# A change to a kernel

A Trainium2 kernel in raw Bass. Each change is traced through the code before it is run; then its result is given, and at the end why.

## The inputs

From the reference program:

~~~python
D_MODEL = 1024
BATCH = 1
SEQ = 1024
DEPTH = 2
DEC_BATCH = 8
DEC_SEQ = 1
PAST_LEN = 8192
PAGE_SIZE = 128
N_EVEN = (DEPTH + 1) // 2
N_ODD = DEPTH // 2
CHUNK = 64
EPS = 1e-6
NEG = -1e30
A_HEADS = 4
A_DK = 128
A_DV = 128
CONV_W = 4
A_QK = A_HEADS * A_DK
A_V = A_HEADS * A_DV
A_CONV_CH = 2 * A_QK + A_V
B_HEADS = 4
B_DK = 128
B_DV = 128
B_QK = B_HEADS * B_DK
B_V = B_HEADS * B_DV
ROPE_BASE = 10000.0
IN_A = A_CONV_CH + 2 * A_HEADS + A_V + 2 * B_QK + 2 * B_V
MIX_A = A_V + B_V
C_HEADS = 4
C_DK = 128
C_DV = 256
C_QK = C_HEADS * C_DK
C_V = C_HEADS * C_DV
IN_C = 2 * C_QK + 2 * C_V + 2 * C_HEADS
D_FF = 4 * D_MODEL
kernel_name = 'hybrid_gdn_retention_mlstm_step'
~~~

The reference program's inputs, by name, type and shape:

~~~text
x_prompt: float32 [1, 1024, 1024]
x_sample: float32 [8, 1, 1024]
state_conv_a: float32 [1, 8, 3, 1536]
state_delta_a: float32 [1, 8, 4, 128, 128]
state_ret_b: float32 [1, 8, 4, 128, 128]
state_mlstm_C: float32 [1, 8, 4, 128, 256]
state_mlstm_n: float32 [1, 8, 4, 128]
state_mlstm_m: float32 [1, 8, 4]
norm_mix_a: float32 [1, 1024]
w_in_a: float32 [1, 1024, 4104]
w_conv_a: float32 [1, 4, 1536]
a_log: float32 [1, 4]
dt_bias: float32 [1, 4]
gdn_gain: float32 [1, 128]
ret_gain: float32 [1, 128]
w_out_a: float32 [1, 1024, 1024]
norm_mix_c: float32 [1, 1024]
w_in_c: float32 [1, 1024, 3080]
b_gate_c: float32 [1, 8]
mlstm_gain: float32 [1, 256]
w_out_c: float32 [1, 1024, 1024]
norm_ffn: float32 [2, 1024]
w_up: float32 [2, 1024, 4096]
w_down: float32 [2, 4096, 1024]
final_gain: float32 [1024]
~~~

## The kernel

This version passes the check below. Parts that the changes do not touch are left out, as marked.

~~~python
from contextlib import ExitStack, contextmanager
import numpy as np
import concourse.bass as bass
from concourse import mybir
ALU = mybir.AluOpType
ACT = mybir.ActivationFunctionType
F32 = mybir.dt.float32
F32R = mybir.dt.float32r
P = 128
D_MODEL = 1024
SEQ = 1024
NB = 8
TOK = SEQ + NB
NT = 3
TT = TOK // NT
KC = D_MODEL // P
HEADS = 4
DK = 128
C = 128
NC_ = SEQ // C
# ... lines 21 to 28 left out
T_AB = 1
T_OUTA = T_AB + 2 * HEADS * 4
T_MLP0 = T_OUTA + KC
T_GC = T_MLP0 + GROUPS * 2 * KC
T_C = T_GC + 1
# ... lines 34 to 45 stand in the diff
V_CONV = 48
V_M0 = V_CONV + 48
V_N0 = V_M0 + NB
V_HIST = V_N0 + HEADS * NB
V_ALL = V_HIST + 12 * 3 * NB
K_ID, K_ONE, K_CAUS = 0, P, 2 * P
# ... lines 52 to 54 left out
class Tally:
    def __init__(self, eng, step):
        self.eng, self.step = eng, step
        self.n, self.names, self.last = {}, {}, None
# ... lines 59 to 64 left out
    def made(self, sem):
        key = sem.name
        self.n[key] = self.n.get(key, 0) + 1
        self.last = (sem, key)
        self.at = self._value(key)
        return sem, 1
    def stepped(self):
        return self.made(self.step)
    def settle(self):
        self.eng.wait_ge(self.last[0], self.at)
    def awaited(self, sem, by=1):
        key = "w " + sem.name
        self.n[key] = self.n.get(key, 0) + by
        return sem, self._value(key)
# ... lines 79 to 91 left out
def build(nc, io):
    with ExitStack() as ctx:
        def sem(name):
            return ctx.enter_context(nc.semaphore(name))
        base = (nc.sbuf_base + 31) // 32 * 32
        cursor = [base]
        def place(name, shape, dtype=F32, at=None):
            size = int(np.prod(shape[1:])) * 4
            if at is None:
                at = cursor[0]
                cursor[0] += (size + 31) // 32 * 32
            return nc.alloc_sbuf_tensor_at(name, list(shape), dtype, offset=at)
        R = TOK * 4
# ... lines 105 to 113 left out
        H = place("h", [P, KC, TOK])
        MIX = place("mix", [P, KC, TOK], at=h_at)
        extra = cursor[0]
        SSQ = place("ssq", [P, TOK])
        SQT = place("sq_third", [P, TOK])
        consts = place("consts", [P, K_ALL])
        vec = place("vec", [P, V_ALL])
        rbc = place("rbc", [P, TOK])
# ... lines 122 to 128 stand in the diff
        samp = place("sample_qkv", [P, 4 * NB])
        kq = place("kq_sample", [P, NB, 2])
        krow = place("k_rows", [NB, P])
        vrow = place("v_rows", [NB, 2 * P])
        eps = place("eps", [P, 4])
# ... lines 134 to 144 left out
        rows_a = place("gate_rows_a", [P, TOK], at=h_at + 7 * R)
        rows_c = place("gate_rows_c", [P, TOK], at=h_at + 7 * R)
        ident, ones, causal = (consts[:, k:k + P] for k in (K_ID, K_ONE, K_CAUS))
        PJ = ctx.enter_context(nc.psum_tensor("proj", [P, NT, 512], F32))
        MB = [ctx.enter_context(nc.psum_tensor(f"bank{b}", [P, 512], F32)) for b in range(5)]
        w_loaded = [sem("w_loaded0"), sem("w_loaded1")]
        w_hi_done, w_split = sem("w_hi_done"), sem("w_split")
# ... lines 152 to 158 stand in the diff
        setup_done = sem("setup_done")
        to_act, to_dve, to_pe = sem("to_act"), sem("to_dve"), sem("to_pe")
        act_to_pe = sem("act_to_pe")
        y_done = sem("y_done")
        full = {r: [sem(f"full_{r}{b}") for b in range(5)] for r in ("dve", "act")}
        drained = {r: [sem(f"drained_{r}{b}") for b in range(5)] for r in ("dve", "act")}
        def third(a, tt):
            return a[:, tt * TT:(tt + 1) * TT]
        def chunk(a, c, n=1):
            return a[:, c * C:(c + n) * C]
# ... lines 169 to 172 left out
        def cut(a, n):
            return a.rearrange("p (n m) -> p n m", n=n)
        XR = {"mix0": 24, "xg1": 48, "hid0": 72, "xg2": 168, "mix1": 192, "xg3": 216, "hid1": 240}
        block = ctx.enter_context(nc.Block())
        @block.sync
        def _(sp):
            for t in range(2):
                sp.dma_start(raw[t][:], io["w_all"][t]).then_inc(w_loaded[t], 16)
            with sp.Fori(0, TILES // 2 - 1) as i:
                for s in range(2):
                    sp.wait_ge(w_split, 2 * i + s + 1)
                    sp.dma_start(raw[s][:], io["w_all"][2 * i + 2 + s]).then_inc(w_loaded[s], 16)
        @block.gpsimd
        def _(pool):
            def split(s, loads, done, free):
# ... lines 188 to 190 left out
                nc.gpsimd.tensor_tensor(w_hi[s][:], raw[s][:], rep(ones, KC), ALU.mult).then_inc(w_hi_done, 1)
                pool.wait_ge(w_hi_done, done)
                nc.gpsimd.tensor_tensor(w_lo[s][:], raw[s][:], w_hi[s][:].bitcast(F32),
                                        ALU.subtract).then_inc(w_split, 1)
            pool.wait_ge(consts_in, 32)
# ... lines 196 to 201 left out
        def _(pe):
            n = Tally(pe, None)
            owner = [None] * 5
            def claim(b, reader):
                if owner[b]:
                    pe.wait_ge(drained[owner[b]][b], n.n["f" + owner[b] + str(b)])
                owner[b] = reader
            def publish(ins, b):
                key = "f" + owner[b] + str(b)
                n.n[key] = n.n.get(key, 0) + 1
                ins.then_inc(full[owner[b]][b], 1)
# ... lines 213 to 215 left out
            def tile_steps(t, slot, X, ready=None, first=False):
                hi, lo = X
                pe.wait_ge(w_split, t + 1)
                for tt in range(NT):
                    if not first:
                        pe.wait_ge(proj_drained, 3 * t + tt - 2)
                    for k in range(KC):
                        if ready is not None:
                            pe.wait_ge(x_ready, ready + 3 * k + tt + 1)
                        for j, (w, x) in enumerate(((w_hi, hi), (w_hi, lo), (w_lo, hi))):
                            last = nc.tensor.matmul(PJ[:, tt, 0:TT], w[slot][:, k, :],
# ... lines 227 to 229 left out
                        if k == KC - 1:
                            last.then_inc(proj_full, 1)
                        yield
            def norm_finish(number):
                pe.wait_ge(ssq_added, 21 * (number + 1))
                for tt in range(NT):
                    claim(tt, "act")
                    publish(nc.tensor.matmul(MB[tt][:, 0:TT], ones, third(SSQ, tt), start=True, stop=True), tt)
            def over_partitions(lhs, src, reader):
                for tt in range(NT):
                    claim(tt, reader)
                    publish(nc.tensor.matmul(MB[tt][:, 0:TT], lhs, third(src, tt), start=True, stop=True), tt)
            def per_chunk(b, reader, half, f):
                claim(b, reader)
                for q in range(4):
                    last = f(MB[b][:, q * C:(q + 1) * C], 4 * half + q)
                publish(last, b)
            def turned(b, reader, src, half):
                per_chunk(b, reader, half, lambda o, c: nc.tensor.transpose(o, chunk(src, c), ident))
            def mm(o, l, r, start=True, stop=True):
                return nc.tensor.matmul(o, l, r, start=start, stop=stop)
            def sel(row, rows):
                return consts[0:rows, K_ID + row:K_ID + row + 1].broadcast_to([rows, P])
            def sample_outer(values):
                pe.wait_ge(*n.awaited(to_pe))
                claim(4, "dve")
                nc.tensor.transpose(MB[4][0:NB, 0:P], small[:, 0:NB], ident)
                for j, v in enumerate(values):
                    last = nc.tensor.transpose(MB[4][0:NB, (j + 1) * P:(j + 2) * P], v, ident)
# ... lines 259 to 266 stand in the diff
                    for x in (10, 12):
                        yield "norm"
                        pe.wait_ge(*n.awaited(act_to_pe))
                        over_partitions(ones, s[x], "act")
                else:
# ... lines 272 to 276 left out
                pe.wait_ge(*n.awaited(to_pe))
# ... lines 278 to 286 left out
                if delta:
                    LT, Pm, Dm, E = s[12], s[11], s[14], s[15]
                    for lv in range(LEVELS):
                        for half in range(2):
                            yield "level"
                            pe.wait_ge(*n.awaited(to_pe))
                            per_chunk(half, "dve", half,
                                      lambda o, c: mm(o, chunk(LT, c), chunk(Dm, c) if lv else ident))
                        for half in range(2):
                            yield "level"
                            pe.wait_ge(*n.awaited(to_pe))
# ... lines 298 to 301 left out
                Kd, V, qg, QKT = s[16], s[17], s[10], s[13]
                yield "scan"
                pe.wait_ge(*n.awaited(to_pe))
                for c in range(NC_):
                    if c:
                        yield "state"
                        pe.wait_ge(*n.awaited(to_pe))
# ... lines 309 to 313 left out
                    if delta:
                        yield "residual"
                        pe.wait_ge(*n.awaited(to_pe))
# ... lines 317 to 319 left out
                        pe.wait_ge(*n.awaited(to_pe))
# ... lines 321 to 325 left out
                pe.wait_ge(*n.awaited(to_pe))
# ... lines 327 to 334 left out
                pe.wait_ge(*n.awaited(to_pe))
                for half in range(2):
                    claim(half, "dve")
                    publish(mm(MB[half][:], krow[0:NB, :], s[13][0:NB, half * 512:(half + 1) * 512]), half)
                yield "output"
                pe.wait_ge(*n.awaited(act_to_pe))
                over_partitions(ones, s[12], "act")
# ... lines 342 to 350 stand in the diff
                yield "operands"
                pe.wait_ge(*n.awaited(to_pe))
                for half in range(2):
                    turned(half, "dve", k, half)
# ... lines 355 to 360 left out
                Kd, V0, V1, qw, QKW = s[16], s[17], s[13], s[10], s[11]
                yield "scan"
                pe.wait_ge(*n.awaited(to_pe))
                for c in range(NC_):
# ... lines 365 to 378 stand in the diff
                claim(4, "dve")
                for b in range(NB):
                    for j in range(2):
                        mm(MB[4][:, j * NB + b:j * NB + b + 1], ss_c[:, b, j * P:(j + 1) * P], samp[:, b:b + 1])
# ... lines 383 to 386 left out
                for j in range(2):
                    yield "outer"
                    pe.wait_ge(*n.awaited(to_pe))
                    for half in range(2):
                        claim(half, "dve")
                        publish(mm(MB[half][:], krow[0:NB, :], s[11][0:NB, half * 512:(half + 1) * 512]), half)
                yield "output"
                pe.wait_ge(*n.awaited(act_to_pe))
                for tt in range(NT):
# ... lines 396 to 407 stand in the diff
                for k in range(KC):
# ... lines 409 to 415 stand in the diff
                    claim(half, "dve")
                    for q in range(4):
                        last = nc.tensor.transpose(MB[half][:, q * count:(q + 1) * count],
                                                   rows[0:count, (4 * half + q) * C:(4 * half + q + 1) * C],
                                                   consts[0:count, K_ID:K_ID + count])
                    publish(last, half)
            def projections(t0, count, X):
                for t in range(t0, t0 + count):
                    yield from tile_steps(t, t % 2, X)
            def weave(mixer, following, fill):
# ... lines 426 to 428 left out
                for _ in following:
                    pass
            XA, XB = ops
            pe.wait_ge(setup_done, 1)
# ... lines 433 to 441 stand in the diff
                weave(mixer, following, DELTA_FILL if u < HEADS else RETENTION_FILL)
# ... lines 443 to 460 stand in the diff
            tt_, ts_, stt = nc.vector.tensor_tensor, nc.vector.tensor_scalar, nc.vector.scalar_tensor_tensor
            def take(b):
                v.wait_ge(*n.awaited(full["dve"][b]))
                return MB[b]
            def done(b):
                return n.made(drained["dve"][b])
            def step(ins):
                ins.then_inc(*n.stepped())
                n.settle()
            def tell(sem):
                n.settle()
                v.sem_inc(*n.made(sem))
            def drain(t, tt, f):
                v.wait_ge(proj_full, 3 * t + tt + 1)
                f(PJ[:, tt, 0:TT], tt).then_inc(proj_drained, 1)
            def vcol(k):
                return vec[:, k:k + 1]
            def norm_chunk(c, tt, number, gain, X):
                hh = H[:, c, tt * TT:(tt + 1) * TT]
                if X is not None:
                    hi, lo = (x[:, c, tt * TT:(tt + 1) * TT] for x in X)
                    step(ts_(hi, hh, vcol(gain + c), None, ALU.mult))
                    stt(lo, hh, vcol(gain + c), hi.bitcast(F32), ALU.mult, ALU.subtract).then_inc(x_ready, 1)
                v.wait_ge(*n.awaited(sq_made))
                if c:
                    tt_(third(SSQ, tt), third(SSQ, tt), third(SQT, tt), ALU.add).then_inc(ssq_added, 1)
                    v.wait_ge(ssq_added, 21 * number + 3 * (c - 1) + tt + 1)
# ... lines 488 to 498 left out
            def projections(s, t0, u, count):
                order = (3, 0, 1, 2) if count == 4 else (4, 5, 2, 3, 0, 1)
                for j in range(count):
                    yield from project_steps(t0 + count * u + j, s[order[j]], QSCALE if (count, order[j]) == (6, 1) else None)
# ... lines 503 to 512 left out
            def residual(t0, c, number, gain, X, reload=False, wait=True):
                if reload:
                    v.wait_ge(h_in[c], 16 * reload)
                for tt in range(NT):
                    hh = H[:, c, tt * TT:(tt + 1) * TT]
                    drain(t0 + c, tt, lambda ps, tt: tt_(hh, hh, ps, ALU.add))
                    v.wait_ge(proj_drained, 3 * (t0 + c) + tt + 1)
                    norm_chunk(c, tt, number, gain, X)
# ... lines 521 to 530 left out
            def mixer_ab(s, h, delta, unit):
                def gate():
                    v.wait_ge(*n.awaited(to_dve))
                    step(stt(MIX[:, unit, :], s[16][:], 1.0, s[3][:], ALU.add, ALU.mult))
                def conv(x):
                    blk = x * HEADS + h
                    src, dst = s[x], s[4 + x]
# ... lines 538 to 551 left out
                if delta:
# ... lines 553 to 558 left out
                    for c in range(NC_):
                        last = ts_(chunk(s[11], c), chunk(s[7], c), gcol[:, c, h:h + 1], 0.0, ALU.subtract, ALU.min)
# ... lines 561 to 672 left out
                sm = [small[:, j * NB:(j + 1) * NB] for j in range(12)]
# ... lines 674 to 679 left out
                nc.vector.tensor_copy(sm[0], ks).then_inc(*done(4))
# ... lines 681 to 692 left out
                tt_(OT[:, SEQ:TOK] if not delta else sm[7], sm[2], sm[3], ALU.add).then_inc(*n.made(to_pe))
# ... lines 694 to 696 left out
                nc.vector.tensor_copy(vrow[:, 0:P], ps[0:NB, P:2 * P]).then_inc(*done(4))
# ... lines 698 to 709 left out
                for half in range(2):
                    ps = take(half)
                    x = s[9][:, half * 512:(half + 1) * 512]
                    tt_(x, x, ps[:], ALU.add).then_inc(*done(half))
                tell(to_act)
                yield "output"
                v.wait_ge(*n.awaited(to_dve))
# ... lines 717 to 719 left out
            def mixer_c(s, h):
                q, k = s[0], s[1]
                for tt in range(NT):
                    ps = take(tt)
                    nc.vector.tensor_copy(third(s[12], tt), ps[:, 0:TT]).then_inc(*done(tt))
                n.settle()
# ... lines 726 to 731 stand in the diff
                nc.vector.tensor_copy(samp[:, 0:NB], q[:, SEQ:TOK])
                for j in range(3):
                    nc.vector.tensor_copy(samp[:, (j + 1) * NB:(j + 2) * NB], s[j + 1][:, SEQ:TOK])
                step(ts_(MIX[:, 2 * h, :], s[16][:], 1.0, None, ALU.add))
                yield "gate 0"
                v.wait_ge(*n.awaited(to_dve))
# ... lines 738 to 740 left out
                tt_(s[10][:], q[:], s[6][:], ALU.mult).then_inc(*n.made(to_pe))
                yield "operands"
                for half in range(2):
                    ps = take(half)
                    tt_(cut(chunk(s[16], 4 * half, 4), 4), cut(ps[:], 4),
                        cut(chunk(s[11], 4 * half, 4), 4)[:, :, C - 1:C].broadcast_to([P, 4, C]), ALU.mult).then_inc(*done(half))
                for half in range(2):
                    ps = take(2 + half)
                    nc.vector.tensor_copy(chunk(s[17], 4 * half, 4), ps[:]).then_inc(*done(2 + half))
                for half in range(2):
                    b = (4, 0)[half]
                    ps = take(b)
                    nc.vector.tensor_copy(chunk(s[13], 4 * half, 4), ps[:]).then_inc(*done(b))
                n.settle()
                for half in range(2):
                    ps = take(1 + half)
                    x = chunk(s[11], 4 * half, 4)
                    tt_(x, ps[:], x, ALU.mult).then_inc(*done(1 + half))
                n.settle()
                nc.vector.memset(S[:], 0.0).then_inc(*n.made(to_pe))
# ... lines 761 to 771 stand in the diff
                step(tt_(sm[1], n0, qs, ALU.mult))
                tt_(sm[0], qs, ks, ALU.mult).then_inc(*n.made(to_pe))
                yield "sample"
                ps = take(4)
                step(nc.vector.tensor_copy(small[:, 4 * NB:8 * NB], ps[:, 0:4 * NB]))
                tt_(sm[0], ks, sm[8], ALU.mult).then_inc(*done(4))
                tell(to_pe)
# ... lines 779 to 791 stand in the diff
                step(nc.vector.tensor_copy(krow[:], ps[0:NB, 0:P]))
                nc.vector.tensor_copy(vrow[:], ps[0:NB, P:3 * P]).then_inc(*done(4))
                n.settle()
                v.wait_ge(state_in, n.awaited(state_in, 16)[1])
                step(tt_(ss_c[:], ss_c[:], spread(ws, 2 * P), ALU.mult))
                for j in range(2):
# ... lines 798 to 800 left out
                    for half in range(2):
                        ps = take(half)
                        x = ss_c[:, 4 * half:4 * half + 4, j * P:(j + 1) * P]
                        tt_(x, x, cut(ps[:], 4), ALU.add).then_inc(*done(half))
# ... lines 805 to 814 stand in the diff
                    x = s[(12, 14)[j]]
                    step(stt(x[:], x[:], vcol(V_ML + j), s[10][:], ALU.mult, ALU.mult))
                    step(tt_(MIX[:, 2 * h + j, :], MIX[:, 2 * h + j, :], x[:], ALU.mult))
                v.wait_ge(stored, n.awaited(stored, 64)[1])
            def mlp(t0, X, Y, number, gain, Xn):
                def up(t, c):
                    for tt in range(NT):
                        drain(t, tt, lambda ps, tt: tt_(T_third[:], ps, third(rbc, tt), ALU.mult))
                        v.wait_ge(proj_drained, 3 * t + tt + 1)
                        step(stt(U_third[:], T_third[:], 0.0, T_third[:], ALU.max, ALU.mult))
                        hi, lo = (y[:, c, tt * TT:(tt + 1) * TT] for y in Y)
                        step(nc.vector.tensor_copy(hi, U_third[:]))
                        tt_(lo, U_third[:], hi.bitcast(F32), ALU.subtract).then_inc(x_ready, 1)
                v.wait_ge(*n.awaited(rbc_ready))
                with n.loop(GROUPS - 1, {dve_step.name: 2 * NT * KC}) as g:
                    for c in range(KC):
                        up(t0 + 16 * g + c, c)
                    for c in range(KC):
                        for tt in range(NT):
                            hh = H[:, c, tt * TT:(tt + 1) * TT]
                            drain(t0 + 16 * g + 8 + c, tt, lambda ps, tt: tt_(hh, hh, ps, ALU.add))
                t1 = t0 + 16 * (GROUPS - 1)
                for c in range(KC):
                    up(t1 + c, c)
                v.wait_ge(x_ready, XR["hid0" if number == 2 else "hid1"] + 24 * GROUPS)
                for c in range(KC):
                    residual(t1 + 8, c, number, gain, Xn)
            XA, XB = ops
            nc.vector.memset(eps[:, 0:1], EPS)
            nc.vector.memset(eps[:, 1:2], 1.0)
            v.wait_ge(consts_in, 32)
# ... lines 846 to 853 stand in the diff
            step(nc.vector.memset(rows_a[0:36, :], 0.0))
            v.wait_ge(*n.awaited(rbc_ready))
            for tt in range(NT):
                v.wait_ge(proj_full, tt + 1)
                step(tt_(s[12][0:HEADS, tt * TT:(tt + 1) * TT], PJ[0:HEADS, tt, 0:TT], rbc[0:HEADS, tt * TT:(tt + 1) * TT], ALU.mult))
# ... lines 859 to 874 stand in the diff
            n.settle()
            tell(to_act)
# ... lines 877 to 884 stand in the diff
                following = projections(s, T_AB, u + 1, 4) if u < 2 * HEADS - 1 else iter(())
# ... lines 886 to 892 stand in the diff
            v.wait_ge(h_spilled, 16 * KC)
            step(nc.vector.memset(rows_c[0:100, :], 0.0))
            I, F, B, Mr = (s[j][0:HEADS, :] for j in (12, 13, 14, 15))
            for tt in range(NT):
                v.wait_ge(proj_full, 3 * T_GC + tt + 1)
                step(tt_(I[:, tt * TT:(tt + 1) * TT], PJ[0:HEADS, tt, 0:TT], rbc[0:HEADS, tt * TT:(tt + 1) * TT], ALU.mult))
# ... lines 899 to 917 stand in the diff
            tt_(rows_c[32:36, SEQ:TOK], r1[:, SEQ:TOK], m0, ALU.add)
            ts_(rows_c[64:68, :], Mr, -1.0, None, ALU.mult)
# ... lines 920 to 933 stand in the diff
                following = projections(s, T_C, u + 1, 6) if u < HEADS - 1 else iter(())
# ... lines 935 to 941 stand in the diff
                stt(H[:, c, :], H[:, c, :], vcol(V_GAIN["final"] + c), rbc[:], ALU.mult, ALU.mult).then_inc(y_done, 1)
        @block.scalar
        def _(a):
            n = Tally(a, act_step)
            act = nc.scalar.activation
            LNEXP = "natural_log_exp_and_others"
            def take(b):
                a.wait_ge(*n.awaited(full["act"][b]))
                return MB[b]
            def done(b):
                return n.made(drained["act"][b])
            def step(ins):
                ins.then_inc(*n.stepped())
                n.settle()
            def tell(sem):
                n.settle()
                a.sem_inc(*n.made(sem))
            def rsqrt_of_banks(dst, scale, sig):
                for tt in range(NT):
                    ps = take(tt)
                    act(third(dst, tt), ps[:, 0:TT], ACT.Ln, bias=eps[:, 0:1], scale=scale).then_inc(*done(tt))
                n.settle()
                act(dst[:], dst[:], ACT.Exp, scale=-0.5).then_inc(*n.made(sig))
            def squares(c, tt, number):
                hh = H[:, c, tt * TT:(tt + 1) * TT]
                if c >= 2:
                    a.wait_ge(ssq_added, 21 * number + 3 * (c - 2) + tt + 1)
                act(third(SQT if c else SSQ, tt), hh, ACT.Square).then_inc(sq_made, 1)
            def norm_of(t0, number, after=None):
                for c in range(KC):
                    for tt in range(NT):
                        a.wait_ge(proj_drained, 3 * (t0 + c) + tt + 1)
                        squares(c, tt, number)
                    if after:
                        after(c)
                rsqrt_of_banks(rbc, 1.0 / D_MODEL, rbc_ready)
            def store(dst, src):
                a.dma_start(dst, src).then_inc(stored, 16)
# ... lines 980 to 996 stand in the diff
                    act(s[12][:], s[5][:], ACT.Tanh).then_inc(*n.made(to_dve))
                    a.wait_ge(*n.awaited(to_act))
                    act(s[12][:], s[5][:], ACT.Square).then_inc(*n.made(act_to_pe))
                    a.wait_ge(*n.awaited(to_act))
                    act(s[13][:], s[6][:], ACT.Tanh).then_inc(*n.made(to_dve))
# ... lines 1002 to 1005 left out
                else:
                    for x in range(2):
                        rot = s[(12, 14)[x]]
                        act(rot[0:64, :], s[x][64:128, :], ACT.Copy)
                        act(rot[64:128, :], s[x][0:64, :], ACT.Copy).then_inc(*n.made(to_dve))
                    OT = s[11]
                for c in range(NC_):
                    ps = take(2)
                    act(chunk(OT, c), ps[:, 0:C], ACT.Copy).then_inc(*done(2))
                n.settle()
                a.wait_ge(*n.awaited(to_act))
                store(io["s_state_a" if delta else "s_state_b"][h], s[9][:, 0:NB * P])
                store(io["p_state_a" if delta else "p_state_b"][h], S[:, 0:P])
                act(s[12][:], OT[:], ACT.Square).then_inc(*n.made(act_to_pe))
                nc.scalar.preload_act_table_set(LNEXP)
                rsqrt_of_banks(s[12], 1.0 / DK, to_dve)
            def mixer_c(s, h):
                a.wait_ge(*n.awaited(to_act))
                a.dma_start(ss_c[:], io["state_c"][h].rearrange("p (b v) -> p b v", b=NB)).then_inc(state_in, 16)
                for j in range(2):
                    last = act(s[16 + j][:], s[4 + j][:], ACT.Tanh, scale=0.5)
# ... lines 1027 to 1046 stand in the diff
                store(io["s_n"][h], vec[:, V_N0 + h * NB:V_N0 + (h + 1) * NB])
                a.wait_ge(*n.awaited(to_act))
                act(s[10][:], s[12][:], ACT.Square)
                act(s[11][:], s[14][:], ACT.Square).then_inc(*n.made(act_to_pe))
                nc.scalar.preload_act_table_set(LNEXP)
                rsqrt_of_banks(s[10], 1.0 / (2 * P), to_dve)
# ... lines 1053 to 1063 stand in the diff
            rsqrt_of_banks(rbc, 1.0 / D_MODEL, rbc_ready)
            a.wait_ge(x_ready, 24)
            a.wait_ge(mask_in, 16)
            a.dma_start(levels[:], io["levels"].rearrange("p (l m) -> p l m", l=LEVELS)).then_inc(mask_in, 16)
            s = slots[0]
            a.wait_ge(*n.awaited(to_act))
# ... lines 1070 to 1074 left out
            act(rows_a[32:36, :], rows_a[32:36, :], ACT.Tanh, scale=0.5).then_inc(*n.made(to_dve))
            a.wait_ge(*n.awaited(to_act))
            act(negbe[:], gcol[:, :, 0:HEADS], ACT.Exp).then_inc(*n.made(to_dve))
            for u in range(2 * HEADS):
                if u == HEADS:
                    a.wait_ge(proj_drained, 3 * (T_AB + 4 * u))
                    a.dma_start(s[4][:], io["cos"]).then_inc(bconst_in, 16)
                    a.dma_start(s[5][:], io["sin"]).then_inc(bconst_in, 16)
                    a.dma_start(s[8][:, 0:8 * P], io["retention"]).then_inc(bconst_in, 16)
                mixer_ab(s, u % HEADS, u < HEADS)
            def reload(src, base):
                for c in range(KC):
                    a.wait_ge(x_ready, base + 3 * c + 3)
                    a.dma_start(H[:, c, :], src[c]).then_inc(h_in[c], 16)
# ... lines 1089 to 1091 left out
            def spill(c):
                a.dma_start(io["h_spill"][c], H[:, c, :]).then_inc(h_spilled, 16)
            norm_of(T_MLP0 + 16 * (GROUPS - 1) + 8, 2, spill)
            s = slots[1]
            a.dma_start(s[11][0:HEADS, :], io["scan_mask"]).then_inc(mask_in, 16)
            a.wait_ge(*n.awaited(to_act))
            t = s[16][0:HEADS, :]
            step(act(t, s[13][0:HEADS, :], ACT.Abs))
            step(act(t, t, ACT.Exp, scale=-1.0))
            act(t, t, ACT.Ln, bias=eps[0:HEADS, 1:2]).then_inc(*n.made(to_dve))
# ... lines 1102 to 1107 stand in the diff
            norm_of(T_OUTC, 3)
            norm_of(T_MLP1 + 16 * (GROUPS - 1) + 8, 4)
            for c in range(KC):
                a.wait_ge(y_done, c + 1)
                a.dma_start(io["y"][c], H[:, c, :]).then_inc(stored, 16)
# ... lines 1113 to 1136 left out
    half = DK // 2
# ... lines 1138 to 1147 left out
def kernel(x_prompt, x_sample, state_conv_a, state_delta_a, state_ret_b, state_mlstm_C, state_mlstm_n, state_mlstm_m,
# ... lines 1149 to 1210 left out
    io = {k: nc.dram_tensor(k, a.shape, F32, kind="ExternalInput").ap() for k, a in ins.items()}
    io.update({k: nc.dram_tensor(k, s, F32, kind="ExternalOutput").ap() for k, s in outs.items()})
    io["h_spill"] = nc.dram_tensor("h_spill", (KC, P, TOK), F32, kind="Internal").ap()
# ... lines 1214 to 1216 left out
    conv = r["conv_rows"].reshape(P, 12, 3 + 3 * NB)
# ... lines 1218 to 1226 left out
~~~

## The check

Each version is built for the chip and then run in the instruction-level simulator with its race detector on. The run must end, and the outputs must be finite and agree with the reference within bounds. A version can fail by a data race, a semaphore race, a deadlock, NaN or inf, wrong values, a read of memory that it has not written, or a refusal by the build. The simulator fills memory that was never written with NaN and refuses most reads of bytes that still belong to an earlier tile. The race detector takes semaphore waits and drains, with what follows from them, as order. Queue order serves between TensorE's matmuls and transposes, except in the row-tile case below; on another engine it does not order a compute instruction's write after an earlier compute instruction's read, whatever the distance. It also counts as data races, when nothing orders them, two engines on one PSUM bank and 32-partition quadrant, reads included; two matmuls from different row tiles of one tiling mode into one bank and quadrant; and two Pool instructions in which different Q7 cores both read or both write the same 16 partitions, the cores being counted from each operand's start partition. A wait on an engine's compute instruction covers its earlier compute instructions. Most reads of SBUF or PSUM bytes last written under another tensor's name are refused, padding included.

## Change 1, to the kernel above

~~~diff
--- before.py
+++ after.py
@@ -34,12 +34,12 @@
 T_OUTC = T_C + HEADS * 6
 T_MLP1 = T_OUTC + KC
 TILES = T_MLP1 + GROUPS * 2 * KC
-DELTA_FILL = {"conv q": 6, "conv k": 9, "conv v": 9, "norm": 3, "operands": 5, "level": 1, "scan": 1,
-              "state": 1, "residual": 1, "values": 1, "sample": 1, "rows": 1, "outer": 1, "output": 3}
-RETENTION_FILL = {"gate": 5, "rope q": 9, "rope k": 9, "operands": 7, "scan": 6,
-                  "state": 4, "sample": 5, "rows": 5, "outer": 5, "output": 6}
-MLSTM_FILL = {"gate 0": 12, "gate 1": 12, "operands": 8, "scan": 10,
-              "state": 7, "sample": 7, "rows": 7, "outer": 7, "output": 10}
+DELTA_FILL = {"conv q": 20, "conv k": 16, "conv v": 14, "norm": 2, "operands": 8, "level": 0, "scan": 1,
+              "state": 1, "residual": 1, "values": 0, "sample": 2, "rows": 2, "outer": 4, "output": 6}
+RETENTION_FILL = {"gate": 5, "rope q": 10, "rope k": 10, "operands": 8, "scan": 8,
+                  "state": 4, "sample": 4, "rows": 5, "outer": 6, "output": 8}
+MLSTM_FILL = {"gate 0": 12, "gate 1": 8, "operands": 8, "scan": 10,
+              "state": 6, "den": 4, "sample": 8, "rows": 8, "outer": 10, "output": 14}
 V_GAIN = {"mix_a": 0, "ffn0": 8, "mix_c": 16, "ffn1": 24, "final": 32}
 V_GDN, V_RET, V_ML = 40, 41, 42
 V_DTB, V_ALOG, V_BI, V_BF = 44, 45, 46, 47
@@ -122,7 +122,7 @@
         gcol = place("gate_cols", [P, NC_, 36])
         negbe = place("neg_beta_eg", [P, NC_, HEADS])
         convo = place("conv_out_rows", [P, 12, 3 + 3 * NB])
-        S = place("state", [P, 3 * P])
+        S = place("state", [P, 2 * P + 1])
         resid = place("v_resid", [P, P])
         vnew = place("v_new", [P, P])
         small = place("small", [P, 12 * NB])
@@ -152,7 +152,7 @@
         proj_full, proj_drained = sem("proj_full"), sem("proj_drained")
         x_ready = sem("x_ready")
         sq_made, ssq_added, rbc_ready = sem("sq_made"), sem("ssq_added"), sem("rbc_ready")
-        consts_in, x_in, h_in = sem("consts_in"), sem("x_in"), [sem(f"h_in{i}") for i in range(KC)]
+        consts_in, h_in = sem("consts_in"), [sem(f"h_in{i}") for i in range(KC)]
         h_spilled, mask_in, bconst_in = sem("h_spilled"), sem("mask_in"), sem("bconst_in")
         state_in, state_final, stored = sem("state_in"), sem("state_final"), sem("stored")
         dve_step, act_step = sem("dve_step"), sem("act_step")
@@ -259,8 +259,8 @@
                 publish(last, 4)
             def mixer_ab(s, h, delta):
                 if delta:
+                    over_partitions(sel(32 + h, 36), rows_a[0:36, :], "act")
                     over_partitions(sel(h, 36), rows_a[0:36, :], "dve")
-                    over_partitions(sel(32 + h, 36), rows_a[0:36, :], "act")
                     yield "conv q"
                     yield "conv k"
                     yield "conv v"
@@ -342,9 +342,9 @@
             def mixer_c(s, h):
                 over_partitions(sel(h, 100), rows_c[0:100, :], "dve")
                 claim(3, "dve")
+                mm(MB[3][:, NB:2 * NB], sel(64 + h, 100), rows_c[0:100, SEQ:TOK])
                 publish(mm(MB[3][:, 0:NB], sel(96 + h, 100), rows_c[0:100, SEQ:TOK]), 3)
                 over_partitions(sel(32 + h, 100), rows_c[0:100, :], "act")
-                over_partitions(sel(64 + h, 100), rows_c[0:100, :], "act")
                 q, k = s[0], s[1]
                 yield "gate 0"
                 yield "gate 1"
@@ -365,14 +365,25 @@
                     if c:
                         yield "state"
                         pe.wait_ge(*n.awaited(to_pe))
-                    for j, v in enumerate((chunk(V0, c), chunk(V1, c), ones)):
+                    for j, v in enumerate((chunk(V0, c), chunk(V1, c))):
                         claim(j, "act")
                         mm(MB[j][:, 0:C], S[:, j * P:(j + 1) * P], chunk(qw, c), True, False)
                         publish(mm(MB[j][:, 0:C], v, chunk(QKW, c), False, True), j)
+                    if c == 0:
+                        claim(2, "dve")
+                    mm(MB[2][:, c:c + 1], chunk(qw, c), S[:, 2 * P:2 * P + 1], True, False)
+                    last = mm(MB[2][:, c:c + 1], chunk(QKW, c), ones[:, 0:1], False, True)
+                    if c == NC_ - 1:
+                        publish(last, 2)
                     claim(3, "dve")
-                    for j, v in enumerate((chunk(V0, c), chunk(V1, c), ones)):
-                        last = mm(MB[3][:, j * P:(j + 1) * P], chunk(Kd, c), v)
+                    for j, v in enumerate((chunk(V0, c), chunk(V1, c), ones[:, 0:1])):
+                        last = mm(MB[3][:, j * P:j * P + v.shape[1]], chunk(Kd, c), v)
                     publish(last, 3)
+                yield "den"
+                pe.wait_ge(*n.awaited(to_pe))
+                for half in range(2):
+                    per_chunk(2 + half, "dve", half,
+                              lambda o, c: mm(o, small[:, 11 * NB + c:11 * NB + c + 1].broadcast_to([P, P]), ident))
                 yield "sample"
                 pe.wait_ge(*n.awaited(to_pe))
                 pe.wait_ge(state_in, n.awaited(state_in, 16)[1])
@@ -396,12 +407,10 @@
                     claim(tt, "act")
                     mm(MB[tt][:, 0:TT], ones, third(s[10], tt), True, False)
                     publish(mm(MB[tt][:, 0:TT], ones, third(s[11], tt), False, True), tt)
-            def mlp(t0, X, Y, ready, hid, number):
+            def mlp(t0, X, Y, ready, hid):
                 with n.loop(GROUPS - 1, {}) as g:
                     for k in range(KC):
                         tile(t0 + 16 * g + k, (t0 + k) % 2, X, ready if k == 0 else None)
-                        if k == 0:
-                            pass
                     for k in range(KC):
                         tile(t0 + 16 * g + 8 + k, (t0 + k) % 2, Y, hid + 24 * g if k == 0 else None)
                 g = GROUPS - 1
@@ -409,7 +418,6 @@
                     tile(t0 + 16 * g + k, (t0 + k) % 2, X)
                 for k in range(KC):
                     tile(t0 + 16 * g + 8 + k, (t0 + k) % 2, Y, hid + 24 * g if k == 0 else None)
-                norm_finish(number)
             def rows_turned(rows, count):
                 pe.wait_ge(*n.awaited(to_pe))
                 for half in range(2):
@@ -433,9 +441,9 @@
             pe.wait_ge(consts_in, 32)
             tile(0, 0, XA, 0, first=True)
             norm_finish(0)
-            rows_turned(rows_a, 36)
             for _ in projections(T_AB, 4, XA):
                 pass
+            rows_turned(rows_a, 36)
             for u in range(2 * HEADS):
                 mixer = mixer_ab(slots[0], u % HEADS, u < HEADS)
                 following = projections(T_AB + 4 * u + 4, 4 if u < 2 * HEADS - 1 else 0, XA)
@@ -443,18 +451,20 @@
             for k in range(KC):
                 tile(T_OUTA + k, (T_OUTA + k) % 2, XA, XR["mix0"] if k == 0 else None)
             norm_finish(1)
-            mlp(T_MLP0, XB, XA, XR["xg1"], XR["hid0"], 2)
+            mlp(T_MLP0, XB, XA, XR["xg1"], XR["hid0"])
             tile(T_GC, T_GC % 2, XB, XR["xg2"])
-            rows_turned(rows_c, 100)
+            norm_finish(2)
             for _ in projections(T_C, 6, XB):
                 pass
+            rows_turned(rows_c, 100)
             for u in range(HEADS):
                 following = projections(T_C + 6 * u + 6, 6 if u < HEADS - 1 else 0, XB)
                 weave(mixer_c(slots[1], u), following, MLSTM_FILL)
             for k in range(KC):
                 tile(T_OUTC + k, (T_OUTC + k) % 2, XB, XR["mix1"] if k == 0 else None)
             norm_finish(3)
-            mlp(T_MLP1, XA, XB, XR["xg3"], XR["hid1"], 4)
+            mlp(T_MLP1, XA, XB, XR["xg3"], XR["hid1"])
+            norm_finish(4)
         @block.vector
         def _(v):
             n = Tally(v, dve_step)
@@ -726,6 +736,7 @@
                 for c in range(NC_):
                     last = ts_(chunk(s[11], c), chunk(s[12], c), gcol[:, c, h:h + 1], 0.0, ALU.add, ALU.min)
                 ps = take(3)
+                nc.vector.tensor_copy(small[:, 10 * NB:11 * NB], ps[:, NB:2 * NB])
                 tt_(small[:, 8 * NB:9 * NB], ps[:, 0:NB], s[12][:, SEQ:TOK], ALU.add).then_inc(*done(3))
                 tell(to_act)
                 v.wait_ge(*n.awaited(to_dve))
@@ -761,11 +772,19 @@
                 yield "scan"
                 for c in range(NC_):
                     ps = take(3)
-                    stt(S[:], S[:], s[6][:, c * C + C - 1:c * C + C], ps[:, 0:3 * P], ALU.mult, ALU.add).then_inc(*done(3))
+                    stt(S[:], S[:], s[6][:, c * C + C - 1:c * C + C], ps[:, 0:2 * P + 1], ALU.mult, ALU.add).then_inc(*done(3))
                     n.settle()
                     if c < NC_ - 1:
                         tell(to_pe)
                         yield "state"
+                ps = take(2)
+                rec = small[:, 11 * NB:12 * NB]
+                nc.vector.tensor_copy(rec, ps[:, 0:NC_]).then_inc(*done(2))
+                n.settle()
+                step(stt(rec, rec, -1.0, rec, ALU.mult, ALU.max))
+                step(tt_(rec, rec, gcol[:, :, HEADS + h], ALU.max))
+                nc.vector.reciprocal(rec, rec).then_inc(*n.made(to_pe))
+                yield "den"
                 qs, ks = samp[:, 0:NB], samp[:, NB:2 * NB]
                 sm = [small[:, j * NB:(j + 1) * NB] for j in range(12)]
                 n0 = vec[:, V_N0 + h * NB:V_N0 + (h + 1) * NB]
@@ -779,13 +798,16 @@
                 yield "rows"
                 ws = s[6][:, SEQ:TOK]
                 step(tt_(sm[2], sm[6], sm[8], ALU.mult))
+                step(tt_(sm[7], sm[7], ws, ALU.mult))
+                step(tt_(sm[7], sm[7], sm[2], ALU.add))
+                step(stt(sm[7], sm[7], -1.0, sm[7], ALU.mult, ALU.max))
+                step(tt_(sm[7], sm[7], sm[10], ALU.max))
+                step(nc.vector.reciprocal(sm[7], sm[7]))
                 for j in range(2):
                     step(tt_(sm[4 + j], sm[4 + j], ws, ALU.mult))
                     step(tt_(sm[9], sm[2], samp[:, (2 + j) * NB:(3 + j) * NB], ALU.mult))
-                    step(tt_(s[(12, 14)[j]][:, SEQ:TOK], sm[4 + j], sm[9], ALU.add))
-                step(tt_(sm[7], sm[7], ws, ALU.mult))
-                step(tt_(sm[7], sm[7], sm[2], ALU.add))
-                step(stt(s[15][:, SEQ:TOK], sm[7], -1.0, sm[7], ALU.mult, ALU.max))
+                    step(tt_(sm[4 + j], sm[4 + j], sm[9], ALU.add))
+                    step(tt_(s[(12, 14)[j]][:, SEQ:TOK], sm[4 + j], sm[7], ALU.mult))
                 step(tt_(n0, n0, ws, ALU.mult))
                 step(tt_(n0, n0, sm[0], ALU.add))
                 ps = take(4)
@@ -805,10 +827,13 @@
                 n.settle()
                 tell(to_act)
                 v.wait_ge(*n.awaited(to_dve))
-                step(tt_(s[15][:], s[15][:], s[7][:], ALU.max))
-                step(nc.vector.reciprocal(s[15][:], s[15][:]))
-                step(tt_(s[12][:], s[12][:], s[15][:], ALU.mult))
-                tt_(s[14][:], s[14][:], s[15][:], ALU.mult).then_inc(*n.made(to_act))
+                for half in range(2):
+                    ps = take(2 + half)
+                    for x in (12, 14):
+                        o = chunk(s[x], 4 * half, 4)
+                        last = tt_(o, o, ps[:], ALU.mult)
+                    last.then_inc(*done(2 + half))
+                tell(to_act)
                 yield "output"
                 v.wait_ge(*n.awaited(to_dve))
                 for j in range(2):
@@ -846,8 +871,8 @@
             for a, m in ((V_CONV, 48), (V_GDN, 4)):
                 last = ts_(vec[:, a:a + m], vec[:, a:a + m], 0.5, None, ALU.mult)
             last.then_inc(setup_done, 1)
-            v.wait_ge(x_in, 16 * KC)
             for c in range(KC):
+                v.wait_ge(h_in[c], 16)
                 for tt in range(NT):
                     norm_chunk(c, tt, 0, V_GAIN["mix_a"], XA)
             s = slots[0]
@@ -859,16 +884,21 @@
                 tt_(rows_a[32:36, tt * TT:(tt + 1) * TT], PJ[32:36, tt, 0:TT],
                     rbc[32:36, tt * TT:(tt + 1) * TT], ALU.mult).then_inc(proj_drained, 1)
             v.wait_ge(proj_drained, NT)
+            first = projections(s, T_AB, 0, 4)
             a = s[12][0:HEADS, :]
             ts_(a, a, vec[0:HEADS, V_DTB:V_DTB + 1], None, ALU.add).then_inc(*n.made(to_act))
             n.settle()
+            next(first)
             v.wait_ge(*n.awaited(to_dve))
             step(ts_(negea[0:HEADS, :], negea[0:HEADS, :], -1.0, None, ALU.mult))
             step(stt(a, a, 0.0, s[13][0:HEADS, :], ALU.max, ALU.add))
             step(ts_(a, a, negea[0:HEADS, :], None, ALU.mult))
+            next(first)
             v.wait_ge(mask_in, 16)
             step(nc.vector.tensor_tensor_scan(rows_a[0:HEADS, :], s[11][0:HEADS, :], a, 0.0, ALU.mult, ALU.add))
             ts_(rows_a[32:36, :], rows_a[32:36, :], 0.5, 0.5, ALU.mult, ALU.add).then_inc(*n.made(to_pe))
+            for _ in first:
+                pass
             for half in range(2):
                 ps = take(half)
                 nc.vector.tensor_copy(gcol[:, 4 * half:4 * half + 4, :], cut(ps[:, 0:4 * 36], 4)).then_inc(*done(half))
@@ -877,8 +907,6 @@
             v.wait_ge(*n.awaited(to_dve))
             step(stt(negbe[:], negbe[:], -1.0, gcol[:, :, 32:36], ALU.mult, ALU.mult))
             v.wait_ge(mask_in, 32)
-            for _ in projections(s, T_AB, 0, 4):
-                pass
             for u in range(2 * HEADS):
                 all_drained(T_AB + 4 * u + 3)
                 tell(to_act)
@@ -886,7 +914,7 @@
                 weave(mixer_ab(s, u % HEADS, u < HEADS, u), following, DELTA_FILL if u < HEADS else RETENTION_FILL)
             mix_split(XA, T_OUTA - 1)
             for c in range(KC):
-                residual(T_OUTA, c, 1, V_GAIN["ffn0"], XB, reload=1)
+                residual(T_OUTA, c, 1, V_GAIN["ffn0"], XB, reload=2)
             mlp(T_MLP0, XB, XA, 2, V_GAIN["mix_c"], XB)
             s = slots[1]
             v.wait_ge(*n.awaited(rbc_ready))
@@ -899,19 +927,23 @@
                 tt_(F[:, tt * TT:(tt + 1) * TT], PJ[32:36, tt, 0:TT], rbc[32:36, tt * TT:(tt + 1) * TT],
                     ALU.mult).then_inc(proj_drained, 1)
             all_drained(T_GC)
+            first = projections(s, T_C, 0, 6)
             step(ts_(I, I, vec[0:HEADS, V_BI:V_BI + 1], None, ALU.add))
             ts_(F, F, vec[0:HEADS, V_BF:V_BF + 1], None, ALU.add).then_inc(*n.made(to_act))
             n.settle()
+            next(first)
             v.wait_ge(*n.awaited(to_dve))
             step(stt(F, F, 0.0, s[16][0:HEADS, :], ALU.min, ALU.subtract))
             v.wait_ge(mask_in, 48)
             step(nc.vector.tensor_tensor_scan(B, s[11][0:HEADS, :], F, 0.0, ALU.mult, ALU.add))
             step(nc.vector.tensor_tensor_scan(Mr[:, 0:SEQ], F[:, 0:SEQ], I[:, 0:SEQ], 0.0, ALU.add, ALU.max))
+            next(first)
             m0 = vec[0:HEADS, V_M0:V_M0 + NB]
             step(tt_(Mr[:, SEQ:TOK], F[:, SEQ:TOK], m0, ALU.add))
             step(tt_(Mr[:, SEQ:TOK], Mr[:, SEQ:TOK], I[:, SEQ:TOK], ALU.max))
             step(tt_(rows_c[0:HEADS, :], B, Mr, ALU.subtract))
             r1 = rows_c[0:HEADS, :]
+            next(first)
             nc.vector.tensor_copy(rows_c[32:36, 0:C], r1[:, 0:C])
             tt_(cut(rows_c[32:36, C:SEQ], NC_ - 1), cut(r1[:, C:SEQ], NC_ - 1),
                 cut(Mr[:, 0:SEQ - C], NC_ - 1)[:, :, C - 1:C].broadcast_to([HEADS, NC_ - 1, C]), ALU.add)
@@ -920,14 +952,16 @@
             tt_(rows_c[96:100, :], I, B, ALU.subtract).then_inc(*n.made(to_pe))
             n.settle()
             tell(to_act)
+            for _ in first:
+                pass
             for half in range(2):
                 ps = take(half)
+                nc.vector.tensor_copy(gcol[:, 4 * half:4 * half + 4, HEADS:2 * HEADS], cut(ps[:, 0:400], 4)[:, :, 64:68])
                 nc.vector.tensor_copy(gcol[:, 4 * half:4 * half + 4, 0:HEADS],
                                       cut(ps[:, 0:400], 4)[:, :, 96:100]).then_inc(*done(half))
-            n.settle()
+            tell(to_act)
+            v.wait_ge(*n.awaited(to_dve))
             v.wait_ge(stored, n.awaited(stored, 48)[1])
-            for _ in projections(s, T_C, 0, 6):
-                pass
             for u in range(HEADS):
                 all_drained(T_C + 6 * u + 5)
                 tell(to_act)
@@ -935,7 +969,7 @@
                 weave(mixer_c(s, u), following, MLSTM_FILL)
             mix_split(XB, T_OUTC - 1)
             for c in range(KC):
-                residual(T_OUTC, c, 3, V_GAIN["ffn1"], XA, reload=2)
+                residual(T_OUTC, c, 3, V_GAIN["ffn1"], XA, reload=3)
             mlp(T_MLP1, XA, XB, 4, V_GAIN["final"], None)
             v.wait_ge(*n.awaited(rbc_ready))
             for c in range(KC):
@@ -980,17 +1014,17 @@
             def mixer_ab(s, h, delta):
                 a.wait_ge(*n.awaited(to_act))
                 a.dma_start(s[9][:, 0:NB * P], io["state_a" if delta else "state_b"][h]).then_inc(state_in, 16)
+                if delta:
+                    for tt in range(NT):
+                        ps = take(tt)
+                        act(third(s[8], tt), ps[:, 0:TT], ACT.Copy).then_inc(*done(tt))
                 act(s[16][:], s[3][:], ACT.Tanh, scale=0.5).then_inc(*n.made(to_dve))
                 if delta:
                     a.wait_ge(*n.awaited(to_act))
                     act(s[10][:], s[4][:], ACT.Tanh).then_inc(*n.made(to_dve))
                     a.wait_ge(*n.awaited(to_act))
                     act(s[7][:], s[7][:], ACT.Exp)
-                    act(s[11][:, 0:SEQ], s[11][:, 0:SEQ], ACT.Exp)
-                    for tt in range(NT):
-                        ps = take(tt)
-                        act(third(s[8], tt), ps[:, 0:TT], ACT.Copy).then_inc(*done(tt))
-                    tell(to_dve)
+                    act(s[11][:, 0:SEQ], s[11][:, 0:SEQ], ACT.Exp).then_inc(*n.made(to_dve))
                     a.wait_ge(*n.awaited(to_act))
                     act(s[10][:], s[4][:], ACT.Square).then_inc(*n.made(act_to_pe))
                     a.wait_ge(*n.awaited(to_act))
@@ -1027,20 +1061,19 @@
                 last.then_inc(*n.made(to_dve))
                 a.wait_ge(*n.awaited(to_act))
                 act(s[11][:, 0:SEQ], s[11][:, 0:SEQ], ACT.Exp)
-                act(small[:, 8 * NB:9 * NB], small[:, 8 * NB:9 * NB], ACT.Exp)
-                for dst in (s[6], s[7]):
-                    for tt in range(NT):
-                        ps = take(tt)
-                        act(third(dst, tt), ps[:, 0:TT], ACT.Exp).then_inc(*done(tt))
+                for j in (8, 10):
+                    act(small[:, j * NB:(j + 1) * NB], small[:, j * NB:(j + 1) * NB], ACT.Exp)
+                for tt in range(NT):
+                    ps = take(tt)
+                    act(third(s[6], tt), ps[:, 0:TT], ACT.Exp).then_inc(*done(tt))
                 n.settle()
                 tell(to_dve)
                 for c in range(NC_):
-                    for j, (x, f) in enumerate(((12, ACT.Copy), (14, ACT.Copy), (15, ACT.Abs))):
+                    for j, x in enumerate((12, 14)):
                         ps = take(j)
-                        act(chunk(s[x], c), ps[:, 0:C], f).then_inc(*done(j))
-                n.settle()
+                        act(chunk(s[x], c), ps[:, 0:C], ACT.Copy).then_inc(*done(j))
+                tell(to_dve)
                 a.wait_ge(*n.awaited(to_act))
-                tell(to_dve)
                 store(io["s_state_c"][h].rearrange("p (b v) -> p b v", b=NB), ss_c[:])
                 store(io["p_state_c"][h], S[:, 0:2 * P])
                 store(io["p_n"][h], S[:, 2 * P:2 * P + 1])
@@ -1053,11 +1086,11 @@
             a.dma_start(consts[:], io["consts"]).then_inc(consts_in, 16)
             a.dma_start(vec[:], io["vec"]).then_inc(consts_in, 16)
             for c in range(KC):
-                a.dma_start(H[:, c, :], io["x"][c]).then_inc(x_in, 16)
+                a.dma_start(H[:, c, :], io["x"][c]).then_inc(h_in[c], 16)
             a.dma_start(slots[0][11][0:HEADS, :], io["scan_mask"]).then_inc(mask_in, 16)
             a.wait_ge(setup_done, 1)
-            a.wait_ge(x_in, 16 * KC)
             for c in range(KC):
+                a.wait_ge(h_in[c], 16)
                 for tt in range(NT):
                     squares(c, tt, 0)
             nc.scalar.preload_act_table_set(LNEXP)
@@ -1102,6 +1135,8 @@
             a.wait_ge(*n.awaited(to_act))
             store(io["p_m"], s[15][0:HEADS, SEQ - 1:SEQ])
             store(io["s_m"], s[15][0:HEADS, SEQ:TOK])
+            a.wait_ge(*n.awaited(to_act))
+            act(gcol[:, :, HEADS:2 * HEADS], gcol[:, :, HEADS:2 * HEADS], ACT.Exp).then_inc(*n.made(to_dve))
             for u in range(HEADS):
                 mixer_c(s, u)
             reload(io["h_spill"], XR["mix1"])
~~~

### Trace

1. Hunks in order.
- Fill tables: new counts, key "den".
- `S` shrinks to `[P, 2*P+1]`; `x_in` removed.
- PE `mixer_ab`: the "act" use of banks 0-2 now precedes the "dve" use.
- PE `mixer_c`: extra matmul into `MB[3][:, NB:2*NB]`; one "act" `over_partitions` removed; denominator in `MB[2][:, c]` for "dve"; "den" stage on banks 2, 3.
- `norm_finish` leaves `mlp`; `rows_turned` follows the first projections.
- DVE `mixer_c`: `small` blocks 10, 11, `rec`, `sm[7]`, takes of banks 2, 3, `tell(to_act)`.
- DVE main: `h_in[c]` waits, `first` generators, `reload` 2 and 3, `gcol[..., 4:8]`, a new `to_act`/`to_dve` pair.
- ACT `mixer_ab`: bank copies into `s[8]` moved up, `tell(to_dve)` replaced by `then_inc`.
- ACT `mixer_c`: Exp of block 10, `tell(to_dve)` before the `to_act` wait.
- ACT main: x loads on `h_in[c]`, Exp of `gcol`.

2. `h_in[c]`. The x load gives 16, the first reload 32, the second 48. The waits are 16, `16*2` and `16*3`. Each reload waits on `x_ready`, which DVE raises after its own wait at the lower value, so only one DMA is in flight per semaphore. The counts agree.

3. Bank 2 counts in `mixer_c`. The change adds two PE publishes to "dve": one at c=7 and one in "den" half 0. DVE adds `take(2)` for `rec` and `take(2+0)` at the end. ACT's loop now takes j=0,1 only, matching PE. Bank 3: eight scan publishes, then one "den" publish, taken in DVE's last half. Eight groups share bank 2: group c's `start` clears the bank's bits, but group c-1 is already complete and matmuls run in order. The Trainium skill ("PSUM — Partial Sum Buffer") says that clearing leaves the data. The same holds for the two `MB[3]` gate matmuls in disjoint columns.

4. Can holding banks 2 and 3 from "den" to the end deadlock? Printed PE stages after "den" claim 4 (sample), 0 and 1 (outer), then 0-2 in "output". That last claim follows `act_to_pe`, which follows DVE's `tell(to_act)` after `done(2+half)`. Lines 383-386 are left out. ACT's `tell(to_dve)` now needs only PE's scan, and DVE consumes it late. Per mixer ACT makes three `to_dve` before `rsqrt_of_banks`, as before. No cycle shows.

5. Reordered projections. PE runs four tiles (T_AB..), which need `proj_drained`, before `rows_turned`. DVE exhausts `first` before `take(half)`, and its `to_pe` precedes that exhaustion. DVE's `next(first)` waits only for `proj_full`, which PE supplies without `to_pe`. For T_GC: PE's tile needs `proj_drained` of MLP tiles and `x_ready`; `norm_finish(2)` follows; DVE drains T_GC only after `rbc_ready`, which needs `norm_finish(2)`, which needs `ssq_added` 63, whose last 21 come from the MLP residuals alone. The projections write `s[0..5]`, while the gate code uses `s[11..16]` and `rows`. Body of `project_steps` is left out.

6. New `gcol` pair. DVE: two copies per half, `done` on the second, `tell(to_act)` settles on the last. ACT: third `to_act` wait, Exp on columns 4:8, `to_dve`. DVE waits it before any `mixer_c`, so `gcol[:, :, HEADS+h]` is written before `rec` reads it. The earlier `to_act` (p_m stores) is consumed by ACT before the new one is raised? The new one is issued by the same engine after the first, so value order holds; ACT's waits are cumulative.

7. Dropped `tell(to_dve)` in ACT `mixer_ab`. The increment on the `s[11]` Exp covers the earlier `s[7]` Exp and the `s[8]` copies. The copies now follow the `to_act` from `tell(to_act)` in the unit loop, whose settle covers all DVE reads of the previous unit's `s[8]`. ACT's `take` needs only PE's first `over_partitions`, which needs banks 0-2 drained by the previous `rsqrt_of_banks`, already issued. PE's "dve" claim then waits for ACT's `done`, which does not depend on DVE. Closed.

8. `rec` chain. Copy with `done(2)`, settle, two `step`s, then `reciprocal(rec, rec).then_inc(*n.made(to_pe))`. PE reads after `to_pe`. The next unit's write of `rec` follows `take(2)`, published after those PE reads. The mixer's next DVE instruction after the reciprocal is `step(tt_(sm[1], n0, qs))`, other bytes. Is the new `to_pe` ambiguous against the next one, on `sm[0]`? Before PE's wait for "den" passes, DVE may already raise the following increment, but both come from DVE in order. Between c=7's `S` update and "den" no stray increment exists: tells occur for c<7 only, PE waits at c=1..7.

9. Does anything overwrite `small` blocks 10 or 11 or 8? `small[:, 4*NB:8*NB]` copy and `sm[9]`, `sm[2]` stay clear. Block 10 is written by DVE's copy before the `done(3)` instruction, `tell(to_act)` settles it, ACT applies Exp and tells `to_dve`. `sm[7]` steps are each settled; `sm[2]` is written first.

10. Final scaling. Before it: `n.settle(); tell(to_act)`, then ACT stores `ss_c`, `S`, `vec`. DVE multiplies `s[12]`, `s[14]` chunks, written by ACT before `tell(to_dve)`, which settles on `done(1)`, the last copy. The two multiplies per half write different tensors. Columns SEQ:TOK were scaled by `sm[7]` earlier. One PSUM input per instruction is legal. Is the second `to_act` ordered with ACT's wait for the first? Before the change ACT's `tell(to_dve)` sat after its `to_act` wait, so the second increment came only after ACT had passed the first wait. Now nothing holds DVE, but both increments are DVE's `sem_inc`, each after a settle, so reaching the first value always implies the first increment. The wait is met by one determined increment; the existing `tell(to_pe)` and `proj_drained` patterns are not relied on, only monotonic single-engine order.

11. Mixed increments. `ts_(a, ...).then_inc(to_act)` is followed by `n.settle()`, which waits on `to_act` itself, unchanged. `reciprocal(...)` and `sm[0]` both increment at completion on one FIFO engine.

12. Values. `MB[2][t, c]` = qw·n + Σ QKW[s,t], the earlier denominator per token, on partitions. `gcol[t, c, 4+h]` = exp(-M) from rows 64:68. `mm(o, col.broadcast_to([P,P]), ident)` gives out[m,n] = rec[n], the needed broadcast over value rows. `S[:, 2P]` accumulates Kdᵀ·1; `ps[:, 0:257]` is all written. Operand legality: fp32 matmuls with one moving column and odd width 257 on DVE; the Trainium skill does not say they are barred, and a broadcast stationary operand has the form of `sel`. That the build accepts N=1 is settled by a printed line of the kernel that passes: `mixer_c`'s matmul on `samp[:, b:b + 1]` has one moving column.

13. Weighing. Counts, bank owners and read-after-write orders close on printed lines. The riskiest access is DVE's scaling of `s[12]`/`s[14]` from banks 2, 3, closed by `v.wait_ge(*n.awaited(to_dve))` and `take(2+half)`. Residual risk lies in the unprinted `project_steps` and sample stage, and in the freed `to_act` pair. The forecast is a pass.

Verdict before the run: it passes the check (chance of passing: 62 in 100).

### Result

The version passed the check.

## Why change 1 passed

A near version failed with a data race:

~~~text
RaceCondition: Single-core race (core 0)
READ(s0_11_92) without proper synchronization with prior op WRITE(s0_11_92) which is Activation instruction #54, but this READ is only synchronized with Activation instructions through #52.
Prior Instruction I-20122 : ACT Activation out=[dt.float32@s0_11_92_set:[[1032, 128], [1, 1024]]] in=[dt.float32@s0_11_92_set:[[1032, 128], [1, 1024]], 0, 1, 0] func=ActivationFunctionType.Exp 
[cut]
~~~

From that version to this one:

~~~diff
--- before.py
+++ after.py
@@ -1025,6 +1025,5 @@
                     a.wait_ge(*n.awaited(to_act))
                     act(s[7][:], s[7][:], ACT.Exp)
-                    act(s[11][:, 0:SEQ], s[11][:, 0:SEQ], ACT.Exp)
-                    tell(to_dve)
+                    act(s[11][:, 0:SEQ], s[11][:, 0:SEQ], ACT.Exp).then_inc(*n.made(to_dve))
                     a.wait_ge(*n.awaited(to_act))
                     act(s[10][:], s[4][:], ACT.Square).then_inc(*n.made(act_to_pe))
~~~

The most fragile place is ScalarE's hand-over of the Exp of `s[11]` to its reader in `mixer_ab`. The change moves the three bank copies, each with `.then_inc(*done(tt))`, up above the gate Tanh. In the kernel before the change those copies stood between the Exps and `tell(to_dve)`, so `n.settle()` waited on `done(2)`, which covered both Exps.

The rule comes from the code and the check: `settle` waits only on the semaphore last passed to `made`, and a wait on a compute instruction covers that engine's earlier compute instructions, not its later ones.

In the near version the last `made` before `tell(to_dve)` is the `to_dve` of `act(s[10][:], s[4][:], ACT.Tanh)`, two activations before the `s[11]` Exp. That matches the message: the write I-20122, an Exp over 1024 columns of `s0_11_92`, is Activation #54, and the read is synchronised only through #52. The reader is not named; it is likely a DVE instruction in left-out lines.

The passing line is `act(s[11][:, 0:SEQ], s[11][:, 0:SEQ], ACT.Exp).then_inc(*n.made(to_dve))`, which fires on completion and covers the `s[7]` Exp too. The Trainium skill ("PSUM — Partial Sum Buffer") states that the sequencer only waits for prior instructions to be dispatched, not to complete, and here the wait in `tell` reached only the Tanh, so the near version would likely be at risk on a chip as well (not run).

The trace in hindsight. Step 7 decided it: the increment on the `s[11]` Exp covers the `s[7]` Exp and the `s[8]` copies. Step 13 still ranked the bank 2 and 3 scaling as riskiest.

Step 3 is false in "Bank 3: eight scan publishes, then one 'den' publish": the gate matmuls publish first, and DVE's `take(2 + half)` in the "operands" stage takes bank 3 once more, from a publish in left-out lines. The printed DVE takes of bank 3 in `mixer_c` number eleven (1 + 1 + 8 + 1).

Step 7 is false in two clauses. ACT's `done` does depend on DVE, because the copies follow `a.wait_ge(*n.awaited(to_act))`; no cycle arises, since DVE's `tell(to_act)` precedes its own takes in that unit. In the first unit, banks 0 and 1 were last claimed for "dve" by `rows_turned`, so DVE's `gcol` copies drain them, not `rsqrt_of_banks`.

Steps 4, 5 and 7 rested on left-out lines: the sample stage, `project_steps`, and the DVE readers of `s[8]` and `s[11]`. The result settles, for the build and simulator only, that the freed `to_act` pair is not flagged.

To carry over. When instructions that carry a `then_inc` are moved away from in front of a `tell`, find the last `made` on a compute instruction that `settle` has waited on by then and check that it sits at or after the last write the receiver reads.
